# A change to a kernel

A Trainium2 kernel in Tile. Each change is traced through the code before it is run; then its result is given, and at the end why.

## The inputs

From the reference program:

~~~python
D_MODEL = 2048
BATCH = 1
SEQ = 512
DEPTH = 1
MIX_WIDTH = D_MODEL
ATTN_WIDTH = MIX_WIDTH // 2
SSM_WIDTH = MIX_WIDTH - ATTN_WIDTH
ATTN_HEAD_DIM = 128
ATTN_HEADS = ATTN_WIDTH // ATTN_HEAD_DIM
MOBA_BLOCK = 256
MOBA_TOPK = 3
Q_CHUNK = 32
SSM_HEAD_DIM = 64
SSM_HEADS = SSM_WIDTH // SSM_HEAD_DIM
SSM_GROUPS = 2
SSM_HEADS_PER_GROUP = SSM_HEADS // SSM_GROUPS
SSM_STATE = 128
SSM_CONV = 4
SSD_CHUNK = 128
XBC_WIDTH = SSM_WIDTH + 2 * SSM_GROUPS * SSM_STATE
IN_COLS = 3 * ATTN_WIDTH + SSM_WIDTH + XBC_WIDTH + SSM_HEADS
SPLIT_POINTS = (ATTN_WIDTH, 2 * ATTN_WIDTH, 3 * ATTN_WIDTH,
                3 * ATTN_WIDTH + SSM_WIDTH, 3 * ATTN_WIDTH + SSM_WIDTH + XBC_WIDTH)
D_FF = 5632
FFN_CONV = 3
EPS = 1e-6
kernel_name = "hymba_moba_ssd_convglu"
_drawn_inputs = setup_inputs
def setup_inputs(seed: int = 0) -> dict:
    key = jax.random.key(seed)
    ks = jax.random.split(key, 17)
    def nrm(k, shape, scale):
        return jax.random.normal(k, shape, jnp.float32) * scale
    x = nrm(ks[0], (BATCH, SEQ, D_MODEL), 1.0)
    norm1_w = 1.0 + nrm(ks[1], (DEPTH, D_MODEL), 0.02)
    w_in = nrm(ks[2], (DEPTH, D_MODEL, IN_COLS), D_MODEL ** -0.5)
    q_norm_w = 1.0 + nrm(ks[3], (DEPTH, ATTN_HEAD_DIM), 0.02)
    k_norm_w = 1.0 + nrm(ks[4], (DEPTH, ATTN_HEAD_DIM), 0.02)
    ssm_conv_w = nrm(ks[5], (DEPTH, SSM_CONV, XBC_WIDTH), SSM_CONV ** -0.5)
    ssm_conv_b = nrm(ks[6], (DEPTH, XBC_WIDTH), 0.02)
    dt0 = jnp.exp(jax.random.uniform(ks[7], (DEPTH, SSM_HEADS), jnp.float32,
                                     minval=math.log(1e-3), maxval=math.log(1e-1)))
    dt_bias = dt0 + jnp.log(-jnp.expm1(-dt0))
    a_log = jnp.log(jax.random.uniform(ks[8], (DEPTH, SSM_HEADS), jnp.float32, minval=1.0, maxval=16.0))
    d_skip = 1.0 + nrm(ks[9], (DEPTH, SSM_HEADS), 0.1)
    ssm_norm_w = 1.0 + nrm(ks[10], (DEPTH, SSM_WIDTH), 0.02)
    w_out = nrm(ks[11], (DEPTH, MIX_WIDTH, D_MODEL), MIX_WIDTH ** -0.5)
    norm2_w = 1.0 + nrm(ks[12], (DEPTH, D_MODEL), 0.02)
    w_up = nrm(ks[13], (DEPTH, D_MODEL, 2 * D_FF), D_MODEL ** -0.5)
    ffn_conv_w = nrm(ks[14], (DEPTH, FFN_CONV, 2 * D_FF), FFN_CONV ** -0.5)
    ffn_conv_b = nrm(ks[15], (DEPTH, 2 * D_FF), 0.02)
    w_down = nrm(ks[16], (DEPTH, D_FF, D_MODEL), D_FF ** -0.5)
    return {"x": x, "norm1_w": norm1_w, "w_in": w_in, "q_norm_w": q_norm_w, "k_norm_w": k_norm_w,
            "ssm_conv_w": ssm_conv_w, "ssm_conv_b": ssm_conv_b, "dt_bias": dt_bias, "a_log": a_log,
            "d_skip": d_skip, "ssm_norm_w": ssm_norm_w, "w_out": w_out, "norm2_w": norm2_w,
            "w_up": w_up, "ffn_conv_w": ffn_conv_w, "ffn_conv_b": ffn_conv_b, "w_down": w_down}
def setup_inputs(seed=0):
    import zlib
    import numpy as np
    out = dict(_drawn_inputs(seed))
    spreads = {}
    factors = {'norm1_w': 2.95,
     'q_norm_w': 8.0,
     'k_norm_w': 8.0,
     'ssm_conv_b': 3.015,
     'ssm_norm_w': 4.67,
     'norm2_w': 4.558,
     'ffn_conv_b': 4.542,
     'd_skip': 24.324}
    for name, (base, spread) in spreads.items():
        noise = np.random.default_rng([zlib.crc32(name.encode()), seed]).standard_normal(out[name].shape)
        drawn = base * np.exp(spread * noise) if base else spread * noise
        out[name] = __import__('jax').numpy.asarray(drawn.astype(out[name].dtype))
    for name, factor in factors.items():
        out[name] = (out[name] * factor).astype(out[name].dtype)
    return out
~~~

## The kernel

This version passes the check below.

~~~python
import math
from contextlib import ExitStack
import concourse.bass as bass
import concourse.tile as tile
from concourse import mybir
from concourse._compat import with_exitstack
import concourse._compat as _compat
def _warn_once_fixed(msg, *args, **kwargs):
    kwargs.pop("level", None)
    pass
_compat.warn_once_per_call_stack = _warn_once_fixed
_compat.log.warn_once_per_call_stack = _warn_once_fixed
try:
    import concourse.bass as _b
    _b.log.warn_once_per_call_stack = _warn_once_fixed
except Exception:
    pass
F32 = mybir.dt.float32
F32R = mybir.dt.float32r
BF = mybir.dt.bfloat16
AF = mybir.ActivationFunctionType
OP = mybir.AluOpType
AX = mybir.AxisListType
D = 2048
S = 512
NK = D // 128
DH = 128
NH = 8
FF = 5632
NQ = 4
FT = FF // 128 // NQ
EPS = 1e-6
NEG = -1e30
_PC, _n = {}, 0
for _name, _w in (("nw1", 16), ("nw2", 16), ("sw", 8), ("qw", 1), ("kw", 1), ("dtb", 16),
                  ("alog", 16), ("dskip", 16), ("scw", 48), ("scb", 12)):
    _PC[_name] = _n
    _n += _w
NPC = _n
_PC["fcw"], _PC["fcb"], NPF = 0, 264, 352
def plan():
    L = []
    def fm(c0):
        L.extend(("fm", c0, h) for h in range(2))
    XB = 4096
    L.extend(("wide", XB, k) for k in range(0, NK, 2))
    fm(XB + 1024), fm(XB + 1280)
    L.extend(("z0", h, k) for h in range(2) for k in range(0, NK, 2))
    def pair(p):
        h = 2 * p
        fm(h * DH), fm(1024 + h * DH), fm(h * DH + DH)
        L.extend(("v", p, k) for k in range(0, NK, 4))
        fm(1024 + h * DH + DH)
    pair(0), pair(1)
    for i in range(4):
        fm(XB + 512 + i * 128)
    fm(XB + 1024 + 128), fm(XB + 1280 + 128)
    L.extend(("wide", 3072 + 512, k) for k in range(0, NK, 2))
    pair(2), pair(3)
    return L
OK_ORDER = list(range(8, 16)) + list(range(8))
def layout(x, norm1_w, w_in, q_norm_w, k_norm_w, ssm_conv_w, ssm_conv_b, dt_bias, a_log,
           d_skip, ssm_norm_w, w_out, norm2_w, w_up, ffn_conv_w, ffn_conv_b, w_down):
    import numpy as np
    c = np.ascontiguousarray
    xT = c(x[0].T.reshape(NK, 128, S))
    W = w_in[0].reshape(NK, 128, -1)
    def pack(blk):
        return blk.transpose(1, 0, 2).reshape(128, -1)
    wi, wz = [], []
    for kind, a, k in plan():
        if kind == "fm":
            wi.append(pack(W[k * 8:k * 8 + 8, :, a:a + 128]))
        elif kind == "wide":
            wi.append(pack(W[k:k + 2, :, a:a + 512]))
        elif kind == "v":
            wi.append(pack(W[k:k + 4, :, 2048 + a * 256:2048 + a * 256 + 256]))
        else:
            blk = W[k:k + 2]
            if a == 0:
                blk = np.concatenate([blk[:, :, 3072:3072 + 248], blk[:, :, 5632:5648]], axis=2)
            else:
                blk = blk[:, :, 3072 + 248:3072 + 512]
            wz.append(pack(blk))
    wi, wz = c(np.stack(wi)), c(np.stack(wz))
    Wo = w_out[0].reshape(NK, 128, D)
    wo = c(np.stack([pack(Wo[OK_ORDER[k:k + 2], :, :512]) for k in range(0, NK, 2)]
                    + [pack(Wo[OK_ORDER[k:k + 8], :, j * 128:j * 128 + 128])
                       for j in range(4, NK) for k in (0, 8)]))
    Wu = w_up[0].reshape(2, 8, 128, 2, FF // 128, 128)
    wu = c(Wu.transpose(4, 3, 0, 2, 1, 5).reshape(-1, 128, 1024))
    Wd = w_down[0].reshape(NQ, FT, 128, NK, 128)
    Wd = Wd.transpose(0, 3, 2, 1, 4)
    wda = c(Wd[:, :, :, :8].reshape(NQ * NK, 128, 1024))
    wdb = c(Wd[:, :, :, 8:].reshape(NQ * NK, 128, 384))
    pp = np.zeros((128, NPC), x.dtype)
    pf = np.zeros((128, NPF), x.dtype)
    def put(name, arr, pp=pp):
        pp[:, _PC[name]:_PC[name] + arr.shape[1]] = arr
    put("nw1", norm1_w[0].reshape(16, 128).T)
    put("nw2", norm2_w[0].reshape(16, 128).T)
    put("sw", ssm_norm_w[0].reshape(8, 128).T)
    put("qw", q_norm_w[0][:, None])
    put("kw", k_norm_w[0][:, None])
    for n, a in (("dtb", dt_bias), ("alog", a_log), ("dskip", d_skip)):
        put(n, np.broadcast_to(a[0][None], (128, 16)))
    put("scw", ssm_conv_w[0].reshape(4, 12, 128).transpose(2, 1, 0).reshape(128, 48))
    put("scb", ssm_conv_b[0].reshape(12, 128).T)
    put("fcw", ffn_conv_w[0].reshape(3, 88, 128).transpose(2, 1, 0).reshape(128, 264), pf)
    put("fcb", ffn_conv_b[0].reshape(88, 128).T, pf)
    return {"xT": xT, "wi": wi, "wz": wz, "wo": wo, "wu": wu, "wda": wda, "wdb": wdb, "pp": pp, "pf": pf}
@with_exitstack
def body(ctx, tc, xT, wi, wz, wo, wu, wda, wdb, pp, pf, outT, dbg={}):
    nc = tc.nc
    V, A_, T, G = nc.vector, nc.scalar, nc.tensor, nc.gpsimd
    consts = ctx.enter_context(tc.tile_pool(name="consts", bufs=1))
    wpool = ctx.enter_context(tc.tile_pool(name="w", bufs=3))
    psum = ctx.enter_context(tc.tile_pool(name="psum", bufs=4, space=bass.MemoryType.PSUM))
    dram = ctx.enter_context(tc.tile_pool(name="scratch", bufs=1, space=bass.MemoryType.DRAM))
    work = ExitStack()
    wk = work.enter_context(tc.tile_pool(name="work", bufs=1))
    ctx.enter_context(tc.manual_schedule())
    def acc_tile():
        return psum.tile([128, 512], F32, name="acc", bufs=5)
    def sm_tile():
        return psum.tile([128, 512], F32, name="sm", bufs=3)
    RW = 1024
    pieces = []
    raw_q = []
    state = {"dma": 0, "split": 0}
    def add_chunk(src, width, cuts, uses):
        ci = len(raw_q)
        raw_q.append((src, width))
        o = 0
        for w, u in zip(cuts, uses):
            pieces.append((ci, o, w, u))
            o += w
    raws, his = {}, {}
    def issue_dma(upto):
        while state["dma"] <= min(upto, len(raw_q) - 1):
            ci = state["dma"]
            src, width = raw_q[ci]
            r = wpool.tile([128, RW], F32, name="raw")
            nc.sync.dma_start(r[:, :width], src)
            raws[ci] = r
            state["dma"] += 1
    def issue_split(upto):
        while state["split"] <= min(upto, len(pieces) - 1):
            i = state["split"]
            ci, o, w, _ = pieces[i]
            issue_dma(ci)
            h = wpool.tile([128, 528], F32R, name="hi")
            l = wpool.tile([128, 528], F32R, name="lo")
            src = raws[ci][:, o:o + w]
            A_.activation(h[:, :w], src, AF.Copy)
            V.tensor_tensor(l[:, :w], src, h[:, :w].bitcast(F32), op=OP.subtract)
            his[i] = (h, l)
            state["split"] += 1
    def dump(n, ap):
        if n in dbg:
            nc.sync.dma_start(dbg[n], ap)
    A = [consts.tile([128, S], F32R, name=f"A{k}") for k in range(NK)]
    B = [consts.tile([128, S], F32R, name=f"B{k}") for k in range(NK)]
    C = [consts.tile([128, S], F32, name=f"C{k}") for k in range(NK)]
    par = consts.tile([128, NPC], F32, name="par")
    identf = consts.tile([128, 128], F32, name="identf")
    identb = consts.tile([128, 128], BF, name="identb")
    tri = consts.tile([128, 128], F32, name="tri")
    ones = consts.tile([128, 128], F32, name="ones")
    maskb = consts.tile([128, 256], BF, name="maskb")
    rbc = consts.tile([128, S], F32, name="rbc")
    rstd = consts.tile([128, 4], F32, name="rstd")
    epsms = consts.tile([128, 4], F32, name="epsms")
    nhalf = consts.tile([128, 8], F32, name="nhalf")
    ebase = consts.tile([128, 1], F32, name="ebase")
    ea_log = consts.tile([128, 16], F32, name="ea_log")
    def pc(name, i=0, n=1):
        o = _PC[name] + i
        return (p2["par"] if name[0] == "f" else par)[:, o:o + n]
    def make_consts():
        G.memset(nhalf, -0.5)
        G.memset(ebase, math.e)
        G.memset(ones, 1.0)
        G.memset(tri, 1.0)
        G.memset(identf, 1.0)
        G.affine_select(tri, tri, pattern=[[1, 128]], base=0, channel_multiplier=-1,
                        compare_op=OP.is_ge, fill=0.0)
        G.affine_select(identf, identf, pattern=[[1, 128]], base=0, channel_multiplier=-1,
                        compare_op=OP.is_equal, fill=0.0)
        V.tensor_copy(identb, identf)
        V.tensor_tensor(maskb[:, :128], tri, identf, op=OP.subtract)
        V.tensor_scalar(maskb[:, :128], maskb[:, :128], NEG, None, op0=OP.mult)
        V.memset(maskb[:, 128:], NEG)
    def stat_mm(ssq):
        p = sm_tile()
        for t in range(4):
            T.matmul(p[:, t:t + 1], ssq[:, t * 128:(t + 1) * 128], ones[:, 0:1], start=True, stop=True)
        V.tensor_scalar(rstd, p[:, 0:4], 1.0 / D, EPS, op0=OP.mult, op1=OP.add)
    def stat_bc():
        p = sm_tile()
        for t in range(4):
            T.transpose(p[:, t * 128:(t + 1) * 128], rstd[:, t:t + 1].to_broadcast([128, 128]), identf)
        A_.activation(rbc, p, AF.Copy)
    def g_norm1(ssq):
        yield
        stat_mm(ssq)
        V.tensor_scalar(epsms, rstd, EPS, None, op0=OP.mult)
        G.tensor_tensor(rstd, rstd, nhalf[:, 0:4], op=OP.pow)
        G.tensor_tensor(ea_log, ebase.to_broadcast([128, 16]), pc("alog", 0, 16), op=OP.pow)
        yield
        stat_bc()
        st["n1"] = True
    def tmp():
        return wk.tile([128, 516], F32, name="t", bufs=5)
    u_t = wk.tile([128, 516], F32, name="u")
    st = {}
    gens = []
    def spawn(g, every=1):
        next(g)
        gens.append([g, every, -1])
    def advance():
        for e in gens:
            e[2] += 1
        slow = [e for e in gens if e[1] > 1 and e[2] >= e[1]]
        slow = max(slow, key=lambda e: e[2]) if slow else None
        for e in list(gens):
            if e is slow or (e[1] == 1 and e[2] >= 1):
                e[2] = 0
                try:
                    next(e[0])
                except StopIteration:
                    gens.remove(e)
    locks = set()
    def lock(n):
        while n in locks:
            yield
        locks.add(n)
    def ssm_group(g):
        return dict(xs=wk.tile([128, 4, 512], F32, name="xs"),
                    Bf=wk.tile([128, S], F32, name="Bf"), Bt=wk.tile([128, 4, 128], F32, name="Bt"),
                    Cf=wk.tile([128, S], F32, name="Cf"), sz=wk.tile([128, 4, 512], F32, name="sz"))
    def g_conv(acc, ci, sg, kind, fi):
        V.tensor_tensor(u_t[:, 3:515], acc, rbc, op=OP.mult)
        t = tmp()
        A_.activation(t[:, :S], u_t[:, 3:515], AF.Identity, bias=pc("scb", ci), scale=pc("scw", ci * 4 + 3))
        for j in range(3):
            V.scalar_tensor_tensor(t[:, :S], u_t[:, j:j + S], pc("scw", ci * 4 + j), t[:, :S],
                                   op0=OP.mult, op1=OP.add)
        yield
        if kind == "xs":
            s = tmp()[:, :S]
        else:
            s = sg[kind]
        A_.activation(s, t[:, :S], AF.Silu)
        yield
        yield
        if kind == "Cf":
            return
        p = sm_tile()
        for c in range(4):
            T.transpose(p[:, c * 128:(c + 1) * 128], s[:, c * 128:(c + 1) * 128], identf)
        dst = sg["xs"][:, :, fi * 128:(fi + 1) * 128] if kind == "xs" else sg["Bt"]
        A_.activation(dst, p.rearrange("p (c f) -> p c f", c=4), AF.Copy)
    dtr = wk.tile([128, 4, 16], F32, name="dtr")
    loga = wk.tile([128, 4, 16], F32, name="loga")
    def g_dt():
        yield
        f = lambda x: x.rearrange("p a b -> p (a b)")
        d = f(dtr)
        xde = wk.tile([128, 512], F32, name="xde")
        na, e, s, s2, q = (xde[:, i * 64:(i + 1) * 64] for i in range(5))
        V.scalar_tensor_tensor(na, d, -1.0, d, op0=OP.mult, op1=OP.min)
        G.tensor_tensor(e, ebase.to_broadcast([128, 64]), na, op=OP.pow)
        for _ in range(4):
            yield
        V.tensor_scalar(s, e, 2.0, None, op0=OP.add)
        V.reciprocal(s, s)
        V.tensor_tensor(s, e, s, op=OP.mult)
        V.tensor_tensor(s2, s, s, op=OP.mult)
        V.tensor_scalar(q, s2, 1.0 / 17, None, op0=OP.mult)
        for n in (15, 13, 11, 9, 7, 5, 3):
            V.scalar_tensor_tensor(q, q, 1.0 / n, s2, op0=OP.add, op1=OP.mult)
        V.scalar_tensor_tensor(q, q, 1.0, s, op0=OP.add, op1=OP.mult)
        V.tensor_scalar(d, d, 0.0, None, op0=OP.max)
        V.scalar_tensor_tensor(d, q, 2.0, d, op0=OP.mult, op1=OP.add)
        V.scalar_tensor_tensor(loga, dtr, -1.0, ea_log[:, None, :].to_broadcast([128, 4, 16]),
                               op0=OP.mult, op1=OP.mult)
        st["dt"] = True
    def g_ssm(g, sg):
        while "dt" not in st or "sz%d" % g not in st:
            yield
        hs = slice(g * 8, g * 8 + 8)
        acs = wk.tile([128, 4, 8], F32, name="acs")
        ex = wk.tile([128, 3, 4, 8], F32, name="ex")
        la = wk.tile([128, 4, 8], F32, name="la")
        V.tensor_copy(la, loga[:, :, hs])
        yield
        p = sm_tile()
        for i, m in enumerate((tri, ones)):
            T.matmul(p[:, i * 32:(i + 1) * 32], m, la.rearrange("p a b -> p (a b)"), start=True, stop=True)
        fl = lambda i: ex[:, i].rearrange("p a b -> p (a b)")
        V.tensor_copy(acs.rearrange("p a b -> p (a b)"), p[:, :32])
        V.tensor_copy(fl(2), p[:, 32:64])
        V.tensor_copy(fl(0), p[:, :32])
        V.tensor_tensor(fl(1), fl(2), fl(0), op=OP.subtract)
        A_.activation(ex, ex, AF.Exp)
        h = wk.tile([128, 512], F32, name="h")
        yield
        pr = sm_tile()
        T.transpose(pr[:32, :128], acs.rearrange("p a b -> p (a b)"), identf)
        row = wk.tile([32, 128], F32, name="row")
        V.tensor_copy(row, pr[:32, :128])
        drow = dram.tile([4, 8, 128], F32, name="drow%d" % g)
        nc.sync.dma_start(drow.rearrange("a b c -> (a b) c"), row)
        pb = sm_tile()
        for c in range(4):
            cs = slice(c * 128, (c + 1) * 128)
            T.matmul(pb[:, cs], sg["Bf"][:, cs], sg["Cf"][:, cs], start=True, stop=True)
        cbm = sg["Bf"].rearrange("p (a b) -> p a b", a=4)
        V.tensor_tensor(cbm, pb.rearrange("p (a b) -> p a b", a=4), tri[:, None, :].to_broadcast([128, 4, 128]),
                        op=OP.mult)
        bc = lambda x: x[:, :, None].to_broadcast([128, 8, 64])
        hv = lambda x: x.rearrange("p (a b) -> p a b", a=8)
        for c in range(4):
            cs = slice(c * 128, (c + 1) * 128)
            E = [wk.tile([128, 4, 128], F32, name="E", bufs=2) for _ in range(2)]
            for i in range(2):
                nc.sync.dma_start(E[i], drow[c:c + 1, 4 * i:4 * i + 4, :].to_broadcast([128, 4, 128]))
            yield
            yield
            for hh in range(8):
                V.tensor_scalar(E[hh // 4][:, hh % 4, :], E[hh // 4][:, hh % 4, :],
                                acs[:, c, hh:hh + 1], 0.0, op0=OP.subtract, op1=OP.min)
            for i in range(2):
                A_.activation(E[i], E[i], AF.Exp)
            yield
            xdt = wk.tile([128, 512], F32, name="xdt")
            xde = wk.tile([128, 512], F32, name="xde")
            V.tensor_tensor(hv(xdt), hv(sg["xs"][:, c, :]), bc(dtr[:, c, hs]), op=OP.mult)
            for i in range(2):
                V.tensor_tensor(E[i], E[i], cbm[:, c:c + 1, :].to_broadcast([128, 4, 128]), op=OP.mult)
            if c < 3:
                V.tensor_tensor(hv(xde), hv(xdt), bc(ex[:, 1, c, :]), op=OP.mult)
            yield
            yield
            pd = sm_tile()
            for hh in range(8):
                T.matmul(pd[:, hh * 64:(hh + 1) * 64], E[hh // 4][:, hh % 4, :],
                         xdt[:, hh * 64:(hh + 1) * 64], start=True, stop=True)
            y = wk.tile([128, 512], F32, name="y")
            V.tensor_tensor(hv(y), hv(sg["xs"][:, c, :]), bc(pc("dskip", g * 8, 8)), op=OP.mult)
            V.tensor_tensor(y, y, pd, op=OP.add)
            if c > 0:
                po = sm_tile()
                T.matmul(po, sg["Cf"][:, cs], h, start=True, stop=True)
                t = tmp()[:, :S]
                V.tensor_tensor(hv(t), hv(po), bc(ex[:, 0, c, :]), op=OP.mult)
                V.tensor_tensor(y, y, t, op=OP.add)
            if c < 3:
                ps = sm_tile()
                T.matmul(ps, sg["Bt"][:, c, :], xde, start=True, stop=True)
                if c == 0:
                    A_.activation(h, ps, AF.Copy)
                else:
                    V.tensor_tensor(hv(h), hv(h), bc(ex[:, 2, c, :]), op=OP.mult)
                    V.tensor_tensor(h, h, ps, op=OP.add)
            yield
            V.tensor_tensor(y, y, sg["sz"][:, c, :], op=OP.mult)
            t = tmp()[:, :S]
            ss = wk.tile([128, 1], F32, name="ss", bufs=2)
            A_.activation(t, y, AF.Square, accum_out=ss)
            V.tensor_scalar(ss, ss, 1.0 / 512, EPS, op0=OP.mult, op1=OP.add)
            G.tensor_tensor(ss, ss, nhalf[:, 0:1], op=OP.pow)
            V.tensor_scalar(y, y, ss, None, op0=OP.mult)
            yield
            yield
            pt = sm_tile()
            for f in range(4):
                T.transpose(pt[:, f * 128:(f + 1) * 128], y[:, f * 128:(f + 1) * 128], identf)
            for f in range(4):
                i = g * 4 + f
                A_.activation(C[8 + i][:, cs], pt[:, f * 128:(f + 1) * 128], AF.Copy, scale=pc("sw", i))
        st["ssm%d" % g] = True
    def g_q(acc, hd):
        qh = wk.tile([128, S], F32R, name="qh", bufs=2)
        ql = wk.tile([128, S], F32R, name="ql", bufs=2)
        A_.activation(qh, acc, AF.Copy, scale=pc("qw"))
        V.scalar_tensor_tensor(ql, acc, pc("qw"), qh.bitcast(F32), op0=OP.mult, op1=OP.subtract)
        sq = tmp()[:, :S]
        A_.activation(sq, acc, AF.Square)
        hd["q"] = (qh, ql)
        yield
        scq = wk.tile([128, 4], F32, name="scq", bufs=3)
        p = sm_tile()
        for t in range(4):
            T.matmul(p[:, t:t + 1], sq[:, t * 128:(t + 1) * 128], ones[:, 0:1], start=True, stop=True)
        V.scalar_tensor_tensor(scq, p[:, 0:4], 1.0 / DH, epsms, op0=OP.mult, op1=OP.add)
        G.tensor_tensor(scq, scq, nhalf[:, 0:4], op=OP.pow)
        V.tensor_scalar(scq, scq, DH ** -0.5, None, op0=OP.mult)
        hd["scq"] = scq
    def g_head(acc, hd):
        kt = wk.tile([128, S], F32, name="kt")
        A_.activation(kt, acc, AF.Copy, scale=pc("kw"))
        sq = tmp()[:, :S]
        A_.activation(sq, acc, AF.Square)
        yield
        rk = wk.tile([128, 4], F32, name="rk", bufs=2)
        p = sm_tile()
        for t in range(4):
            T.matmul(p[:, t:t + 1], sq[:, t * 128:(t + 1) * 128], ones[:, 0:1], start=True, stop=True)
        V.scalar_tensor_tensor(rk, p[:, 0:4], 1.0 / DH, epsms, op0=OP.mult, op1=OP.add)
        G.tensor_tensor(rk, rk, nhalf[:, 0:4], op=OP.pow)
        yield
        yield from lock("kh")
        p = sm_tile()
        for t in range(4):
            T.transpose(p[:, t * 128:(t + 1) * 128], rk[:, t:t + 1].to_broadcast([128, 128]), identf)
        kh = wk.tile([128, S], F32R, name="kh")
        kl = wk.tile([128, S], F32R, name="kl")
        V.tensor_tensor(kt, kt, p, op=OP.mult)
        A_.activation(kh, kt, AF.Copy)
        V.tensor_tensor(kl, kt, kh.bitcast(F32), op=OP.subtract)
        qh, ql = hd["q"]
        for half in range(2):
            yield
            w = 256 * (half + 1)
            nb_ = half + 1
            Pt = [wk.tile([128, 512], F32, name="P", bufs=2) for _ in range(nb_)]
            def pv(i):
                return Pt[i][:, :w] if half else Pt[0][:, i * 256:(i + 1) * 256]
            ps = [sm_tile() for _ in range(nb_)]
            def sv(i):
                return ps[i][:, :w] if half else ps[0][:, i * 256:(i + 1) * 256]
            mx = wk.tile([128, 2], F32, name="mx", bufs=2)
            sm = wk.tile([128, 2], F32, name="sum", bufs=2)
            nb = wk.tile([128, 2], F32, name="nb", bufs=2)
            for i in range(2):
                qs = slice((2 * half + i) * 128, (2 * half + i + 1) * 128)
                T.matmul(sv(i), qh[:, qs], kh[:, :w], start=True, stop=False)
                T.matmul(sv(i), qh[:, qs], kl[:, :w], start=False, stop=False)
                T.matmul(sv(i), ql[:, qs], kh[:, :w], start=False, stop=False)
                o = w - 256 + 128 * i
                T.matmul(sv(i)[:, o:], identb, maskb[:, :w - o], start=False, stop=True)
                if half:
                    V.reduce_max(mx[:, i:i + 1], sv(i), axis=AX.X)
            if not half:
                V.reduce_max(mx, ps[0].rearrange("p (a b) -> p a b", a=2), axis=AX.X)
            V.scalar_tensor_tensor(nb, mx, -1.0, hd["scq"][:, 2 * half:2 * half + 2], op0=OP.mult, op1=OP.mult)
            for i in range(2):
                t = 2 * half + i
                A_.activation(pv(i), sv(i), AF.Exp, bias=nb[:, i:i + 1], scale=hd["scq"][:, t:t + 1],
                              accum_out=sm[:, i:i + 1])
            V.reciprocal(sm, sm)
            for i in range(2):
                V.tensor_scalar(pv(i), pv(i), sm[:, i:i + 1], None, op0=OP.mult)
            if half:
                locks.discard("kh")
            yield
            yield from lock("PT")
            ph = wk.tile([128, 4, 256], F32R, name="PTh")
            pl = wk.tile([128, 4, 256], F32R, name="PTl")
            for b2 in range(nb_):
                p = sm_tile()
                for b in range(2):
                    for i in range(2):
                        T.transpose(p[:, b * 256 + i * 128:b * 256 + (i + 1) * 128],
                                    pv(i)[:, (2 * b2 + b) * 128:(2 * b2 + b + 1) * 128], identf)
                hv = ph[:, 2 * b2:2 * b2 + 2, :].rearrange("p a b -> p (a b)")
                A_.activation(hv, p, AF.Copy)
                V.tensor_tensor(pl[:, 2 * b2:2 * b2 + 2, :].rearrange("p a b -> p (a b)"), p,
                                hv.bitcast(F32), op=OP.subtract)
            yield
            while "v" not in hd["pair"]:
                yield
            vh, vl = hd["pair"]["v"]
            po = sm_tile()
            hc = slice((hd["i"] % 2) * 128, (hd["i"] % 2) * 128 + 128)
            nkb = 2 * nb_
            for b in range(nkb):
                T.matmul(po[:, :256], vh[:, b, hc], ph[:, b, :], start=b == 0, stop=False)
                T.matmul(po[:, :256], vh[:, b, hc], pl[:, b, :], start=False, stop=False)
                T.matmul(po[:, :256], vl[:, b, hc], ph[:, b, :], start=False, stop=b == nkb - 1)
            locks.discard("PT")
            A_.activation(C[hd["i"]][:, half * 256:(half + 1) * 256], po[:, :256], AF.Copy)
        st["head%d" % hd["i"]] = True
    def mm3(out, ah, al, bh, bl, first, last):
        T.matmul(out, ah, bh, start=first, stop=False)
        T.matmul(out, ah, bl, start=False, stop=False)
        T.matmul(out, al, bh, start=False, stop=last)
    def fm_uses(R, k0, nks, nk_tot, box, done):
        uses = []
        for nk in nks:
            def use(h, l, k0=k0, nk=nk):
                if k0 == 0:
                    box["acc"] = acc_tile()
                for kk in range(nk):
                    k = k0 + kk
                    rh, rl = R(k)
                    mm3(box["acc"], h[:, kk * 128:(kk + 1) * 128], l[:, kk * 128:(kk + 1) * 128], rh, rl,
                        k == 0, k == nk_tot - 1)
                if k0 + nk == nk_tot:
                    done(box["acc"])
            uses.append(use)
            k0 += nk
        return uses
    def wide_use(R, k, box, done, pre=None):
        def use(h, l):
            if pre is not None:
                pre(k)
            if k == 0:
                box["acc"] = [acc_tile() for _ in range(4)]
            rh, rl = R(k)
            for t in range(4):
                ts_ = slice(t * 128, (t + 1) * 128)
                mm3(box["acc"][t], h[:, ts_], l[:, ts_], rh, rl, k == 0, k == NK - 1)
                if k == NK - 1:
                    done(t, box["acc"][t])
        return use
    def tok_use(k0, nk, cols, box, done):
        def use(h, l):
            if k0 == 0:
                box["acc"] = [acc_tile() for _ in range(4)]
            edge = k0 == 0 or k0 + nk == NK
            order = [(kk, t) for t in range(4) for kk in range(nk)] if edge else \
                    [(kk, t) for kk in range(nk) for t in range(4)]
            for kk, t in order:
                k = k0 + kk
                ts_ = slice(t * 128, (t + 1) * 128)
                cc = slice(kk * cols, (kk + 1) * cols)
                o = box["acc"][t][:, :cols]
                T.matmul(o, A[k][:, ts_], h[:, cc], start=k == 0, stop=False)
                T.matmul(o, A[k][:, ts_], l[:, cc], start=False, stop=False)
                T.matmul(o, B[k][:, ts_], h[:, cc], start=False, stop=k == NK - 1)
                if k == NK - 1:
                    done(t, box["acc"][t])
        return use
    XR = lambda k: (A[k], B[k])
    ssq_box = {}
    def load_x(k):
        t = tmp()[:, :S]
        nc.sync.dma_start(t, xT[k])
        ssq_box[k] = t
    def prep_x(k):
        t = ssq_box.pop(k)
        A_.activation(A[k], t, AF.Copy, scale=pc("nw1", k))
        V.scalar_tensor_tensor(B[k], t, pc("nw1", k), A[k].bitcast(F32), op0=OP.mult, op1=OP.subtract)
        if k == 0:
            ssq_box["s"] = wk.tile([128, S], F32, name="y")
            A_.activation(ssq_box["s"], t, AF.Square)
        else:
            A_.activation(t, t, AF.Square)
            V.tensor_tensor(ssq_box["s"], ssq_box["s"], t, op=OP.add)
    sgs = {}
    ii = [0, 0]
    def next_src(kind):
        j = 1 if kind == "z0" else 0
        src = (wz if j else wi)[ii[j]]
        ii[j] += 1
        return src
    def add_fm(done):
        box = {}
        for h in range(2):
            add_chunk(next_src("fm"), 1024, [512, 512], fm_uses(XR, 8 * h, [4, 4], NK, box, done))
    def conv_done(g, kind, ci, fi=0):
        def done(acc):
            if g not in sgs:
                sgs[g] = ssm_group(g)
            spawn(g_conv(acc, ci, sgs[g], kind, fi))
        return done
    def wide(done, srcs, R, pre=None, tok=False):
        box = {}
        for k in range(0, NK, 2):
            mk = (lambda kk: tok_use(kk, 1, 512, box, done)) if tok else \
                 (lambda kk: wide_use(R, kk, box, done, pre))
            add_chunk(srcs(k), 1024, [512, 512], [mk(k), mk(k + 1)])
    def first_pre(k):
        if k + 4 < NK:
            load_x(k + 4)
        if k + 3 < NK:
            prep_x(k + 3)
        if k == NK - 2:
            spawn(g_norm1(ssq_box["s"]))
    first_acc = {}
    def g_first():
        while "n1" not in st:
            yield
        for t in range(4):
            spawn(g_conv(first_acc[t], t, sgs[0], "xs", t))
            yield
            yield
    def done_first(t, acc):
        first_acc[t] = acc
        if t == 3:
            sgs[0] = ssm_group(0)
            spawn(g_first())
    wide(done_first, lambda k: next_src("wide"), XR, pre=first_pre)
    add_fm(conv_done(0, "Bf", 8))
    add_fm(conv_done(0, "Cf", 10))
    def z0_done(half):
        def done(t, acc):
            sz = sgs[0]["sz"]
            if half == 0:
                V.scalar_tensor_tensor(dtr[:, t, :], acc[:, 248:264], rstd[:, t:t + 1], pc("dtb", 0, 16),
                                       op0=OP.mult, op1=OP.add)
                A_.activation(sz[:, t, 0:248], acc[:, 0:248], AF.Silu, scale=rstd[:, t:t + 1])
                if t == 3:
                    spawn(g_dt())
            else:
                A_.activation(sz[:, t, 248:512], acc[:, 0:264], AF.Silu, scale=rstd[:, t:t + 1])
                if t == 3:
                    st["sz0"] = True
                    spawn(g_ssm(0, sgs[0]))
        return done
    for half in range(2):
        box = {}
        for k in range(0, NK, 2):
            add_chunk(next_src("z0"), 528, [528], [tok_use(k, 2, 264, box, z0_done(half))])
    def add_pair(p):
        pr = {}
        hds = [{"i": 2 * p + i, "pair": pr} for i in range(2)]
        add_fm(lambda acc: spawn(g_q(acc, hds[0]), 2))
        add_fm(lambda acc: spawn(g_head(acc, hds[0]), 2))
        add_fm(lambda acc: spawn(g_q(acc, hds[1]), 2))
        box, vb = {}, {}
        def v_done(t, acc):
            if t == 0:
                vb["v"] = (wk.tile([128, 4, 256], F32R, name="vh"), wk.tile([128, 4, 256], F32R, name="vl"))
            vh, vl = vb["v"]
            A_.activation(vh[:, t, :], acc[:, :256], AF.Copy, scale=rstd[:, t:t + 1])
            V.scalar_tensor_tensor(vl[:, t, :], acc[:, :256], rstd[:, t:t + 1], vh[:, t, :].bitcast(F32),
                                   op0=OP.mult, op1=OP.subtract)
            if t == 3:
                pr["v"] = vb["v"]
        for k in range(0, NK, 4):
            add_chunk(next_src("v"), 1024, [512, 512],
                      [tok_use(k, 2, 256, box, v_done), tok_use(k + 2, 2, 256, box, v_done)])
        add_fm(lambda acc: spawn(g_head(acc, hds[1]), 2))
    add_pair(0)
    add_pair(1)
    for i in range(4):
        add_fm(conv_done(1, "xs", 4 + i, i))
    add_fm(conv_done(1, "Bf", 9))
    add_fm(conv_done(1, "Cf", 11))
    def z1_done(t, acc):
        A_.activation(sgs[1]["sz"][:, t, :], acc, AF.Silu, scale=rstd[:, t:t + 1])
        if t == 3:
            st["sz1"] = True
            spawn(g_ssm(1, sgs[1]))
    wide(z1_done, lambda k: next_src("wide"), XR, tok=True)
    add_pair(2)
    add_pair(3)
    def split_mix(i):
        k = OK_ORDER[i]
        name = "ssm%d" % ((k - 8) // 4) if k >= 8 else "head%d" % k
        while name not in st:
            advance()
        dump("mix%d" % k, C[k])
        A_.activation(A[i], C[k], AF.Copy)
        V.tensor_tensor(B[i], C[k], A[i].bitcast(F32), op=OP.subtract)
        nc.sync.dma_start(C[k], xT[k])
    p2 = {}
    def phase2():
        while gens:
            advance()
        work.close()
        pool = ctx.enter_context(tc.tile_pool(name="work2", bufs=1))
        p2["pool"] = pool
        p2["D1"] = [pool.tile([128, S], F32R, name=f"D1_{k}") for k in range(NK)]
        p2["D2"] = [pool.tile([128, S], F32R, name=f"D2_{k}") for k in range(NK)]
        p2["par"] = pool.tile([128, NPF], F32, name="par2")
        nc.sync.dma_start(p2["par"], pf)
        p2["ssq"] = pool.tile([128, S], F32, name="ssq2")
        p2["ug"] = pool.tile([128, 516], F32, name="ug")
        p2["uv"] = pool.tile([128, 516], F32, name="uv")
        V.memset(p2["ug"][:, 0:2], 0.0)
        V.memset(p2["uv"][:, 0:2], 0.0)
    def tmp2():
        return p2["pool"].tile([128, S], F32, name="t2", bufs=5)
    def g_norm2():
        yield
        yield
        stat_mm(p2["ssq"])
        G.tensor_tensor(rstd, rstd, nhalf[:, 0:4], op=OP.pow)
        yield
        stat_bc()
        st["n2"] = True
    def g_x2(acc, j):
        if "pool" not in p2:
            phase2()
        V.tensor_tensor(C[j], acc, C[j], op=OP.add)
        yield
        dump("x2_%d" % j, C[j])
        A_.activation(p2["D1"][j], C[j], AF.Copy, scale=pc("nw2", j))
        V.scalar_tensor_tensor(p2["D2"][j], C[j], pc("nw2", j), p2["D1"][j].bitcast(F32),
                               op0=OP.mult, op1=OP.subtract)
        if j == 0:
            A_.activation(p2["ssq"], C[j], AF.Square)
        else:
            q = tmp2()
            A_.activation(q, C[j], AF.Square)
            V.tensor_tensor(p2["ssq"], p2["ssq"], q, op=OP.add)
        if j == NK - 1:
            spawn(g_norm2())
    def out_first(t, acc):
        spawn(g_x2(acc, t))
    MR = lambda k: (A[k], B[k])
    out_start = len(pieces)
    wide(out_first, lambda k: wo[k // 2], MR)
    for j in range(4, NK):
        box = {}
        for h in range(2):
            add_chunk(wo[8 + (j - 4) * 2 + h], 1024, [512, 512],
                      fm_uses(MR, 8 * h, [4, 4], NK, box, lambda acc, j=j: spawn(g_x2(acc, j))))
    X2 = lambda k: (p2["D1"][k], p2["D2"][k])
    def g_up(acc, ci, which, fb, ti):
        while "n2" not in st:
            yield
        u = p2["ug" if which == 0 else "uv"]
        V.tensor_tensor(u[:, 2:514], acc, rbc, op=OP.mult)
        t = tmp2()
        A_.activation(t, u[:, 2:514], AF.Identity, bias=pc("fcb", ci), scale=pc("fcw", ci * 3 + 2))
        for j in range(2):
            V.scalar_tensor_tensor(t, u[:, j:j + S], pc("fcw", ci * 3 + j), t, op0=OP.mult, op1=OP.add)
        yield
        if which == 0:
            fb["s"] = tmp2()
            A_.activation(fb["s"], t, AF.Silu)
            return
        V.tensor_tensor(t, fb["s"], t, op=OP.mult)
        A_.activation(A[ti], t, AF.Copy)
        V.tensor_tensor(B[ti], t, A[ti].bitcast(F32), op=OP.subtract)
    GR = lambda k: (A[k], B[k])
    def down_done(q, j):
        def done(acc):
            V.tensor_tensor(C[j], acc, C[j], op=OP.add)
            if q == NQ - 1:
                nc.sync.dma_start(outT[j], C[j])
        return done
    for q in range(NQ):
        for ti in range(FT):
            fb = {}
            for which in range(2):
                ft = q * FT + ti
                box = {}
                done = lambda acc, ci=which * (FF // 128) + ft, which=which, fb=fb, ti=ti: \
                    spawn(g_up(acc, ci, which, fb, ti))
                for h in range(2):
                    add_chunk(wu[(ft * 2 + which) * 2 + h], 1024, [512, 512],
                              fm_uses(X2, 8 * h, [4, 4], NK, box, done))
        for j in range(0, NK, 2):
            bx = [{}, {}]
            for jj in range(2):
                add_chunk(wda[q * NK + j + jj], 1024, [512, 512],
                          fm_uses(GR, 0, [4, 4], FT, bx[jj], None))
            for jj in range(2):
                add_chunk(wdb[q * NK + j + jj], 384, [384],
                          fm_uses(GR, 8, [3], FT, bx[jj], down_done(q, j + jj)))
    load_x(0)
    nc.sync.dma_start(par, pp)
    issue_dma(0)
    for k in range(1, 4):
        load_x(k)
    make_consts()
    V.memset(u_t[:, 0:3], 0.0)
    prep_x(0)
    issue_split(0)
    prep_x(1)
    issue_split(1)
    prep_x(2)
    issue_split(2)
    mix_at = {}
    for j in range(NK):
        mix_at.setdefault(j - (3 if j < 14 else 2), []).append(j)
    for i, (ci, o, w, use) in enumerate(pieces):
        issue_dma(ci + 3)
        use(*his.pop(i))
        issue_split(i + 3)
        for j in mix_at.get(i - out_start, ()):
            split_mix(j)
        advance()
    while gens:
        advance()
    if "pool" not in p2:
        work.close()
_DRAM = ["xT", "wi", "wz", "wo", "wu", "wda", "wdb", "pp", "pf"]
def kernel(**inputs):
    import numpy as _np
    import concourse.bacc as _bacc
    import concourse.tile as _tile
    from concourse.bass_utils import run_bass_kernel_spmd as _run
    nc = _bacc.Bacc("TRN2", target_bir_lowering=False, num_devices=1)
    arrays = layout(**{k: _np.asarray(v) for k, v in inputs.items()})
    args = [nc.dram_tensor(n, arrays[n].shape, mybir.dt.from_np(arrays[n].dtype), kind="ExternalInput").ap()
            for n in _DRAM]
    args.append(nc.dram_tensor("outT", (NK, 128, S), F32, kind="ExternalOutput").ap())
    with _tile.TileContext(nc) as tc:
        body(tc, *args)
    r = _run(nc, [arrays], core_ids=[0])
    y = r.results[0]["outT"].reshape(D, S)
    return _np.ascontiguousarray(y.T)[None]
~~~

## The check

Each version is built for the chip and then run in the instruction-level simulator with its race detector on. The run must end, and the outputs must be finite and agree with the reference within bounds. A version can fail by a data race, a semaphore race, a deadlock, NaN or inf, wrong values, a read of memory that it has not written, or a refusal by the build. The simulator fills memory that was never written with NaN and refuses most reads of bytes that still belong to an earlier tile. Tile gives a tile its slot at its first write; tiles of one tag take their slots in the order in which the code first writes them, while other ready work may be reordered; a deadlock over slots is found when the kernel is built. The race detector takes semaphore waits and drains, with what follows from them, as order. Queue order serves between TensorE's matmuls and transposes, except in the row-tile case below; on another engine it does not order a compute instruction's write after an earlier compute instruction's read, whatever the distance. It also counts as data races, when nothing orders them, two engines on one PSUM bank and 32-partition quadrant, reads included; two matmuls from different row tiles of one tiling mode into one bank and quadrant; and two Pool instructions in which different Q7 cores both read or both write the same 16 partitions, the cores being counted from each operand's start partition. A wait on an engine's compute instruction covers its earlier compute instructions. Most reads of SBUF or PSUM bytes last written under another tensor's name are refused, padding included.

## Change 1, to the kernel above

~~~diff
--- before.py
+++ after.py
@@ -109,10 +109,43 @@
     put("fcw", ffn_conv_w[0].reshape(3, 88, 128).transpose(2, 1, 0).reshape(128, 264), pf)
     put("fcb", ffn_conv_b[0].reshape(88, 128).T, pf)
     return {"xT": xT, "wi": wi, "wz": wz, "wo": wo, "wu": wu, "wda": wda, "wdb": wdb, "pp": pp, "pf": pf}
+class Paced:
+    def __init__(self, eng, key, clk):
+        self.eng, self.key, self.clk = eng, key, clk
+    def cost(self, name, out, args):
+        n = 1
+        for d in out.shape[1:]:
+            n *= d
+        if self.key == "pe":
+            if name == "transpose":
+                return 0.11
+            return (max(n * 1.7, 200) if args[0].dtype == F32 else max(n * 0.42, 55)) / 1000
+        if self.key == "act":
+            return 0.2 + 0.84 * n / 1000
+        if self.key == "pool":
+            return 0.5 + 0.17 * n
+        if name in ("tensor_scalar", "tensor_copy"):
+            return 0.08 + 0.6 * n / 1000
+        if name == "reduce_max":
+            n = 512
+        return 0.08 + 1.05 * n / 1000
+    def __getattr__(self, name):
+        fn = getattr(self.eng, name)
+        def call(out, *args, **kw):
+            c = self.clk
+            t = c[self.key]
+            if c["last"][0] != self.key and self.key != "pe":
+                t = max(t, c["last"][1])
+            c[self.key] = t + self.cost(name, out, args)
+            c["last"] = (self.key, c[self.key])
+            return fn(out, *args, **kw)
+        return call
 @with_exitstack
 def body(ctx, tc, xT, wi, wz, wo, wu, wda, wdb, pp, pf, outT, dbg={}):
     nc = tc.nc
-    V, A_, T, G = nc.vector, nc.scalar, nc.tensor, nc.gpsimd
+    clk = {"pe": 0.0, "act": 0.0, "dve": 0.0, "pool": 0.0, "last": ("pe", 0.0)}
+    V, A_, T, G = (Paced(e, k, clk) for e, k in
+                   ((nc.vector, "dve"), (nc.scalar, "act"), (nc.tensor, "pe"), (nc.gpsimd, "pool")))
     consts = ctx.enter_context(tc.tile_pool(name="consts", bufs=1))
     wpool = ctx.enter_context(tc.tile_pool(name="w", bufs=3))
     psum = ctx.enter_context(tc.tile_pool(name="psum", bufs=4, space=bass.MemoryType.PSUM))
@@ -125,6 +158,7 @@
     def sm_tile():
         return psum.tile([128, 512], F32, name="sm", bufs=3)
     RW = 1024
+    BEHIND = 3.0
     pieces = []
     raw_q = []
     state = {"dma": 0, "split": 0}
@@ -135,7 +169,7 @@
         for w, u in zip(cuts, uses):
             pieces.append((ci, o, w, u))
             o += w
-    raws, his = {}, {}
+    raws, his, ready = {}, {}, {}
     def issue_dma(upto):
         while state["dma"] <= min(upto, len(raw_q) - 1):
             ci = state["dma"]
@@ -152,9 +186,11 @@
             h = wpool.tile([128, 528], F32R, name="hi")
             l = wpool.tile([128, 528], F32R, name="lo")
             src = raws[ci][:, o:o + w]
+            clk["last"] = ("pe", clk["pe"])
             A_.activation(h[:, :w], src, AF.Copy)
             V.tensor_tensor(l[:, :w], src, h[:, :w].bitcast(F32), op=OP.subtract)
             his[i] = (h, l)
+            ready[i] = clk["dve"]
             state["split"] += 1
     def dump(n, ap):
         if n in dbg:
@@ -216,20 +252,24 @@
     st = {}
     gens = []
     def spawn(g, every=1):
-        next(g)
-        gens.append([g, every, -1])
-    def advance():
-        for e in gens:
-            e[2] += 1
-        slow = [e for e in gens if e[1] > 1 and e[2] >= e[1]]
-        slow = max(slow, key=lambda e: e[2]) if slow else None
+        step([g, 0.0])
+    def step(e):
+        clk["last"] = ("pe", clk["pe"])
+        old = clk["pe"], clk["act"], clk["dve"], clk["pool"]
+        try:
+            next(e[0])
+        except StopIteration:
+            if e in gens:
+                gens.remove(e)
+            return
+        if old != (clk["pe"], clk["act"], clk["dve"], clk["pool"]):
+            e[1] = max(clk[k] for k in ("pe", "act", "dve", "pool") if k != "pool" or clk[k] != old[3]) + 0.3
+        if e not in gens:
+            gens.append(e)
+    def advance(force=False):
         for e in list(gens):
-            if e is slow or (e[1] == 1 and e[2] >= 1):
-                e[2] = 0
-                try:
-                    next(e[0])
-                except StopIteration:
-                    gens.remove(e)
+            if force or (clk["pe"] >= e[1] and max(clk["act"], clk["dve"]) < clk["pe"] + BEHIND):
+                step(e)
     locks = set()
     def lock(n):
         while n in locks:
@@ -653,7 +693,7 @@
         k = OK_ORDER[i]
         name = "ssm%d" % ((k - 8) // 4) if k >= 8 else "head%d" % k
         while name not in st:
-            advance()
+            advance(True)
         dump("mix%d" % k, C[k])
         A_.activation(A[i], C[k], AF.Copy)
         V.tensor_tensor(B[i], C[k], A[i].bitcast(F32), op=OP.subtract)
@@ -661,7 +701,7 @@
     p2 = {}
     def phase2():
         while gens:
-            advance()
+            advance(True)
         work.close()
         pool = ctx.enter_context(tc.tile_pool(name="work2", bufs=1))
         p2["pool"] = pool
@@ -773,13 +813,14 @@
         mix_at.setdefault(j - (3 if j < 14 else 2), []).append(j)
     for i, (ci, o, w, use) in enumerate(pieces):
         issue_dma(ci + 3)
+        clk["pe"] = max(clk["pe"], ready.get(i, 0.0))
         use(*his.pop(i))
         issue_split(i + 3)
         for j in mix_at.get(i - out_start, ()):
             split_mix(j)
         advance()
     while gens:
-        advance()
+        advance(True)
     if "pool" not in p2:
         work.close()
 _DRAM = ["xT", "wi", "wz", "wo", "wu", "wda", "wdb", "pp", "pf"]
~~~

### Trace

1. The diff, in order.
   - `class Paced` wraps the four compute engines. It adds a modelled cost to `clk[...]` and forwards the call, with no new tile or operand.
   - `V, A_, T, G` become wrapped engines, and `BEHIND = 3.0` and `ready` are added.
   - `issue_split` resets `clk["last"]` and records `ready[i] = clk["dve"]`. Tags `hi` and `lo` (bufs 3) are unchanged.
   - `spawn`, `step` and `advance` change when each generator takes its next step. That moves every tile allocated in a generator: tags `t`, `sm`, `kt`, `kh`, `P` and others. It also moves the last reads of `acc` (bufs 5).
   - `split_mix`, `phase2` and the tail call `advance(True)`. The main loop raises `clk["pe"]` to `ready[i]`.

2. Legality of the wrapper. `call(out, *args, **kw)` ends in `return fn(out, *args, **kw)`, and every use passes the output first. `nc.sync` is not wrapped. The cost reads `out.shape`, and for PE `args[0].dtype`. Engines and operands are as before, so only emission order changes.

3. `step` and reentry. `next(e[0])` runs before `gens.append(e)`, so `phase2()`, called inside the first step of `g_x2`, drains a list without that generator. `g_first` spawning `g_conv` nests one `step` in another; `advance` walks `list(gens)`, a copy. `e in gens` compares generator objects, which are distinct. This closes.

4. Question: which reads relied on the old cadence? `g_first` holds four `acc` tiles. `done_first` stores them in `first_acc`, and each is freed only after `V.tensor_tensor(u_t[:, 3:515], acc, rbc, op=OP.mult)` in its `g_conv`. Pieces 0..15 are the wide block, 16..19 the `Bf` matrix, 20..23 `Cf`, and piece 24 is the first z0 piece, whose `tok_use` does `box["acc"] = [acc_tile() for _ in range(4)]`. With 5 slots, at most one of `first_acc` may still be unread when piece 24 is emitted.

5. The old cadence. `g_norm1`, spawned in piece 14, sets `n1` after piece 16. `g_first` steps every advance and spawns a conv every second one: after pieces 16, 18, 20, 22 (or one later). All four reads precede piece 24, narrowly. The new cadence must be computed.

6. The clock at the start. Pool costs 0.5 + 0.17·n: five 128-wide operations at 22.26, plus 1.86 and 0.67, end at 113.8. `V.tensor_copy(identb, identf)` follows that, so DVE is about 114.7 after `u_t`'s memset. An ACT operation of 512 costs 0.63, a DVE one 0.62. `prep_x(0)` and `issue_split(0)` give `ready[0]` = 117.8; then `ready[1]` = 120.9 and `ready[2]` = 124.1.

7. Wide block. Piece 0 starts at PE 117.8, `prep_x(3)` adds a chain of four, and PE ends at 120.4 (12 matmuls at 0.215 = 2.58). The split leaves `ready[3]` = 127.2. Each piece with a prep moves DVE about 3.13, so PE starts at `ready[i]`; the last prep is in piece 12, with `ready[15]` about 164.7. Piece 14 starts at 161.6 and ends at 164.2, with DVE at 166.0. The lead is 1.8, so `g_norm1` steps: four fp32 matmuls bring PE to 165.0, and Pool's two `pow` operations end at 170.6. Its next time is 170.9.

8. Pieces 15 to 17. PE ends at 167.6, 170.2 and 172.7. Only after piece 17 is PE at least 170.9. `stat_bc` runs there and `st["n1"]` is set, with PE 173.2. `g_first`, later in the same copy of `gens`, spawns conv 0: DVE 174.6, ACT 175.2, then three DVE operations to 177.1. Both `conv 0` and `g_first` get next time about 177.4.
   Side question: does the `Bf` conv read `rbc` unwritten? It is spawned in piece 19, after `A_.activation(rbc, p, AF.Copy)` was emitted. Closed.

9. Pieces 18 to 23, tracking `g_first`, which needs two steps per conv after each spawn (`yield`, `yield`).
   - 18: PE 175.8, below 177.4, so no step.
   - 19: PE 178.3; the `Bf` conv is spawned in `use`; after the split DVE is 182.05. The lead is 3.7, not under 3.0, so no step.
   - 20: PE 180.9, DVE 182.7. `g_first` passes its second `yield`; nothing is emitted by it.
   - 21: PE 183.5, DVE 184.7. Conv 1 is spawned; DVE goes to 187.8 and `g_first`'s next time is 188.1.
   - 22: PE 186.1, below 188.1, so no step.
   - 23: PE 188.7; the `Cf` conv is spawned; after the split DVE is 192.4, lead 3.7, no step.
   So when piece 24 is emitted, conv 0 and conv 1 have read their accumulators, and `first_acc[2]` and `first_acc[3]` have not been read in the program.

10. How firm is that? Conv 2 needs two further `g_first` steps after conv 1, in two different advances. Even if piece 19's lead had passed, conv 1 would come after piece 20 with a next time near 187; piece 22 would at best take the first `yield`. A small error in the hand figures leaves conv 2 at piece 23 only under favourable roundings, and the 0.7 excess at piece 19 is not near zero.

11. Slots at piece 24. Two of five `acc` slots are held by `first_acc[2]` and `first_acc[3]`. Slots of 0, 1, `Bf` and `Cf` amount to three free ones. The order is `edge`: `(kk, t) for t in range(4)`, so t = 0, 1, 2 get slots, and the first write of t = 3 needs a slot whose release is conv 2's or conv 3's VectorE read, not yet emitted.

12. Could VectorE run that read anyway? After piece 24 comes `issue_split(27)`. Tags `hi` and `lo` have 3 slots, held by pieces 24, 25 and 26 (split through 26 after piece 23). Piece 27 takes piece 24's slot, free only when piece 24's last matmul, t = 3, has read `h` and `l`. ACT's copy and VectorE's `subtract` wait for it. The conv 2 read comes after that `subtract` on VectorE, where the Trainium skill gives a strict FIFO queue, and the body is under `tc.manual_schedule()`, so written order is kept. The cycle is: t = 3 matmul → conv 2 read → split 27 on VectorE → t = 3 matmul. Nothing breaks it.

13. Remaining places, briefly. `tmp()` up to piece 23 takes conv 0's `t`, `Bf`'s `t`, conv 0's `s`, conv 1's `t` and `Cf`'s `t`; that is five, and earlier x tiles are consumed, so no earlier cycle. Later, `kt` (bufs 1) waits on lock `kh`; heads 1 and 2 are 8 pieces apart, about 20 modelled microseconds, so that is less pressing. `split_mix` still forces steps until its name is in `st`.

14. Weighing. The values computed are unaffected and Tile orders the accesses, so races and wrong values are unlikely. The first fault met is the slot cycle at piece 24 over `acc`: the paced `g_first` reads only two of the four wide accumulators in time. The forecast is a deadlock over slots, found when the kernel is built. The residual doubt is the hand-run clock.

Verdict before the run: it deadlocks (chance of passing: 10 in 100).

### Result

The version deadlocked.

~~~text
DeadlockException: Deadlock detected!
Tile hi_752 (needed by I-754, InstActivation from kernel.py::141) is waiting for a slot of tag 'hi' (without tag= or offset=, a tile's tag is its name) of pool 'w' (bufs=3); all of that tag's slots are held by hi_671, hi_695, hi_718.
Tile acc_727 (needed by I-746, InstMatmult from kernel.py::141) is waiting for a slot of tag 'acc' (without tag= or offset=, a tile's tag is its name) of pool 'psum' (bufs=5); all of that tag's slots are held by acc_195, acc_196, acc_724, acc_725, acc_726.
Tile raw_837 (needed by I-838, InstDMACopy from kernel.py::178) is waiting for a slot of tag 'raw' (without tag= or offset=, a tile's tag is its name) of pool 'w' (bufs=3); all of that tag's slots are held by raw_722, raw_764, raw_800.
If the tiles on a line above must be live at the same time, raise bufs= for their tag or give some of them another tag.
  line 837, in kernel: with _tile.TileContext(nc) as tc:
~~~

## Trying a fix

Steps 9 to 12 found it: acc_195 and acc_196 are first_acc[2] and first_acc[3], acc_724 to acc_726 piece 24's t = 0 to 2, acc_727 its t = 3; hi_752 is split 27. Other paced holders of single slots (kt, xs) and double slots (qh) need guards too.

~~~diff
--- before.py
+++ after.py
@@ -461,4 +461,5 @@
         A_.activation(kh, kt, AF.Copy)
         V.tensor_tensor(kl, kt, kh.bitcast(F32), op=OP.subtract)
+        st["kt%d" % hd["i"]] = True
         qh, ql = hd["q"]
         for half in range(2):
@@ -561,4 +562,6 @@
             if k0 == 0:
                 box["acc"] = [acc_tile() for _ in range(4)]
+            while first_acc:
+                advance(True)
             edge = k0 == 0 or k0 + nk == NK
             order = [(kk, t) for t in range(4) for kk in range(nk)] if edge else \
@@ -604,4 +607,6 @@
     def conv_done(g, kind, ci, fi=0):
         def done(acc):
+            while g and "ssm0" not in st:
+                advance(True)
             if g not in sgs:
                 sgs[g] = ssm_group(g)
@@ -626,5 +631,5 @@
             yield
         for t in range(4):
-            spawn(g_conv(first_acc[t], t, sgs[0], "xs", t))
+            spawn(g_conv(first_acc.pop(t), t, sgs[0], "xs", t))
             yield
             yield
@@ -659,7 +664,11 @@
         pr = {}
         hds = [{"i": 2 * p + i, "pair": pr} for i in range(2)]
-        add_fm(lambda acc: spawn(g_q(acc, hds[0]), 2))
-        add_fm(lambda acc: spawn(g_head(acc, hds[0]), 2))
-        add_fm(lambda acc: spawn(g_q(acc, hds[1]), 2))
+        def start(g, acc, hd, name, back):
+            while hd["i"] >= back and name % (hd["i"] - back) not in st:
+                advance(True)
+            spawn(g(acc, hd), 2)
+        add_fm(lambda acc: start(g_q, acc, hds[0], "head%d", 2))
+        add_fm(lambda acc: start(g_head, acc, hds[0], "kt%d", 1))
+        add_fm(lambda acc: start(g_q, acc, hds[1], "head%d", 2))
         box, vb = {}, {}
         def v_done(t, acc):
@@ -675,5 +684,5 @@
             add_chunk(next_src("v"), 1024, [512, 512],
                       [tok_use(k, 2, 256, box, v_done), tok_use(k + 2, 2, 256, box, v_done)])
-        add_fm(lambda acc: spawn(g_head(acc, hds[1]), 2))
+        add_fm(lambda acc: start(g_head, acc, hds[1], "kt%d", 1))
     add_pair(0)
     add_pair(1)
~~~

Four forced advances before piece 24 emit conv 2 and conv 3, so only piece 24's tiles need acc slots; tag t stays within five. Further guards finish ssm0 before group 1's tiles, head i-2 before q of head i, and the read of kt before its next write. Every guard runs outside a generator, and its condition is reachable. The remaining risk is a paced step elsewhere that comes too late, such as a t2 or D1 producer. Chance of passing: 77 in 100.

The patched version passed the check.

The run confirms that emitting all four convs before piece 24 cures the fault for the check; it was not run on a chip. One conv fewer would leave 1 + 4 tiles, so the drain orders more than needed and gives up pacing there. "need guards too" is unproven for `kt`, `xs` and `qh`: no run tested them alone. The last `g_x2` still fills `D1` and `D2` by pacing alone.

## Why change 1 failed

A tile keeps its slot until its last access, and that access must not stand, in its engine's written order, behind an instruction that itself waits for the request of that slot. Where the reads of old holders do stand behind such an instruction, holders plus new requests may not exceed `bufs`: here 2 + 4 against 5. The rule comes from the code and the message. Before change 1, `g_first` stepped on every advance, so all four reads preceded piece 24.

On a chip. The build stops while the instructions are being ordered, so no program exists and nothing reaches a chip.

The trace in hindsight. The forecast of a deadlock was right. Step 9 decided it, and steps 11 and 12 turned it into the cycle reported.

Step 10 is false in "a next time near 187": with the lead test passing at piece 19, conv 1 after piece 20 ends on DVE at about 185.75, so the next time is about 186.05, level with PE after piece 22. By the recounted clock the lead at piece 19 is about 3.7, so the run does not take that branch.

The other clock figures recount to within about 0.15, too little to move any step. Step 1 is too wide in "every tile allocated in a generator": what a generator allocates before its first `yield`, as `g_head` does with `kt`, is still written at `spawn`, as before the change. Step 12 rested on a guess at what `tc.manual_schedule()` does, which is not printed. The result settles step 14's doubt about the hand-run clock as far as two held accumulators. The message names no second fault, and the patched version passed; since it adds other guards as well, its pass does not show whether pacing alone would have kept `kt`, `xs` and `qh` safe.

To carry over. When a change alters when deferred generators are written, count, at each request for one or more tiles of a tag, how many older tiles of that tag still have their last access unwritten, and compare the sum of the two with `bufs`. Where the sum is larger, look which of those unwritten accesses will stand, in their engine's written order under `tc.manual_schedule()`, behind an instruction that waits for the request; if the tiles held by those accesses plus the requested ones, all live together, still exceed `bufs`, the build deadlocks. Do this with the pacing condition run piece by piece.
